# A change to a kernel

A Trainium2 kernel in raw Bass. Each change is traced through the code before it is run; then its result is given, and at the end why.

## The inputs

From the reference program:

~~~python
D_MODEL = 2048
BATCH = 1
SEQ = 256
DEPTH = 1
MIX_WIDTH = D_MODEL
ATTN_WIDTH = MIX_WIDTH // 2
SSM_WIDTH = MIX_WIDTH - ATTN_WIDTH
ATTN_HEAD_DIM = 128
ATTN_HEADS = ATTN_WIDTH // ATTN_HEAD_DIM
MOBA_BLOCK = 256
MOBA_TOPK = 3
Q_CHUNK = 32
SSM_HEAD_DIM = 64
SSM_HEADS = SSM_WIDTH // SSM_HEAD_DIM
SSM_GROUPS = 2
SSM_HEADS_PER_GROUP = SSM_HEADS // SSM_GROUPS
SSM_STATE = 128
SSM_CONV = 4
SSD_CHUNK = 128
XBC_WIDTH = SSM_WIDTH + 2 * SSM_GROUPS * SSM_STATE
IN_COLS = 3 * ATTN_WIDTH + SSM_WIDTH + XBC_WIDTH + SSM_HEADS
SPLIT_POINTS = (ATTN_WIDTH, 2 * ATTN_WIDTH, 3 * ATTN_WIDTH,
                3 * ATTN_WIDTH + SSM_WIDTH, 3 * ATTN_WIDTH + SSM_WIDTH + XBC_WIDTH)
D_FF = 5632
FFN_CONV = 3
EPS = 1e-6
N_META = 16
CONV_W = D_MODEL // 2
N_CONV_GROUPS = 16
CONV_K = 3
RWKV_W = D_MODEL // 2
HEAD_N = 64
N_RWKV_HEADS = RWKV_W // HEAD_N
DECAY_LORA = 96
AAA_LORA = 96
GATE_LORA = 256
FFN_K = 3
RMS_EPS = 1e-6
GN_EPS = 64e-5
DECAY_SCALE = math.exp(-0.5)
def setup_inputs(seed=0):
    out = dict(first_inputs(seed))
    for name, value in second_inputs(seed + 1).items():
        if name != "x":
            out[name + "_2"] = value
    return out
def setup_inputs(seed=0):
    import zlib
    import numpy as np
    out = dict(_drawn_inputs(seed))
    spreads = {}
    factors = {'q_norm_w': 8.0,
     'k_norm_w': 8.0,
     'ssm_norm_w': 3.129,
     'norm2_w': 3.046,
     'ffn_conv_b': 3.011,
     'w_decay_up_2': 126.365,
     'a_up_2': 4.12,
     'a0_2': 3.118,
     'k_k_2': 200.0,
     'k_a_2': 8.184,
     'ln_x_w_2': 200.0,
     'ln_x_b_2': 200.0,
     'meta_tokens_2': 3.142,
     'g_pre_mix_2': 4.021,
     'r_k_2': 7.415,
     'g_post_mix_2': 7.663,
     'g_pre_ffn_2': 5.379,
     'g_post_ffn_2': 7.916,
     'w0_2': 8.0}
    for name, (base, spread) in spreads.items():
        noise = np.random.default_rng([zlib.crc32(name.encode()), seed]).standard_normal(out[name].shape)
        drawn = base * np.exp(spread * noise) if base else spread * noise
        out[name] = __import__('jax').numpy.asarray(drawn.astype(out[name].dtype))
    for name, factor in factors.items():
        out[name] = (out[name] * factor).astype(out[name].dtype)
    return out
~~~

## The kernel

This version passes the check below. Parts that the changes do not touch are left out, as marked.

~~~python
import math
from contextlib import ExitStack
import concourse.bass as bass
from concourse import mybir
ALU = mybir.AluOpType
ACT = mybir.ActivationFunctionType
F32 = mybir.dt.float32
F32R = mybir.dt.float32r
AX_X = mybir.AxisListType.X
P = 128
BIG = 1.0e30
class Semaphores:
# ... lines 13 to 18 left out
class Tally:
    def __init__(self, sem, names, start=0):
        self.sem, self.names, self.start = sem, names.split(), start
    def at(self, name, again=0):
        return self.sem, again * len(self.names) + (self.start + self.names.index(name) + 1)
# ... lines 24 to 37 left out
):
    _, SEQ, D = x.shape
    META = meta_tokens_2.shape[0]
    T1, T2 = SEQ, SEQ + META
    T0 = META
    LEAD = 2
    WARM = 12
# ... lines 45 to 49 left out
    KD = D // P
# ... lines 51 to 74 left out
    S = Semaphores(nc)
# ... lines 76 to 90 left out
    NORM_SIGNALS = dict(sq=4, add=5, ss=1, ms=1, inv=1, rstd=1, hi=16, lo=16)
    HI_NORMS = ("n0", "n1", "n2", "n4")
    def norm_at(name, what, n):
        before = int(name[1]) if what in ("sq", "add", "ss") else HI_NORMS.index(name)
# ... lines 95 to 100 left out
    resid = sb("resid", [P, KD, T2])
    act_hi = sb("act_hi", [P, KD, T2], F32R)
    act_lo = sb("act_lo", [P, KD, T2], F32R)
    ident = sb("ident", [P, P])
    ones = sb("ones", [P, P])
# ... lines 106 to 120 left out
    c_qn = rows_of(q_norm_w, 1)
# ... lines 122 to 149 left out
    def col(c):
        return par[:, c:c + 1]
# ... lines 152 to 159 left out
    M = {}
    for names in (
        [("packs", [NPACK, P], F32), ("x_rows", [2, D], F32), ("meta_rows", [D], F32)],
        [
# ... lines 164 to 166 left out
            ("last_hi", [4, T1], F32R), ("last_lo", [4, T1], F32R), ("out_rows", [2, D], F32),
            ("row_ss", [2, 8], F32),
# ... lines 169 to 172 left out
    M.update(shared([
        ("proj", [45, T1], F32), ("upto", [P], F32), ("causal", [384], F32),
# ... lines 175 to 177 left out
        ("head_r", [4, T1], F32), ("soft", [2, 8], F32),
# ... lines 179 to 212 left out
    proj = M["proj"]
    psum = nc.alloc_psum_tensor("psum", [P, 8, 512], F32)
    y_sq = M["y_sq"][:]
    ones_r, cum_r = M["rows_r"][0:48, 0:P], M["rows_r"][0:48, P:P + T1]
    Z = M["z"]
    Z_A, Z_R, Z_B, Z_K, Z_V = range(5)
    def y_conv(first, n):
        kind = Z_R if first < 4 else Z_K
        return Z[:, kind, first % 4:first % 4 + n, PAD:RT]
# ... lines 222 to 227 stand in the diff
        return Z[:, kind, 2 * q:2 * q + 2]
    def scratch(q):
        return M["low"][:, 0:2] if q else M["bonus"][:, 2:4]
    def over(ap, axis, n):
        wide = ap.unsqueeze(axis)
        shape = list(wide.shape)
# ... lines 234 to 255 left out
    QK = [44 + 6 * n for n in range(4)]
# ... lines 257 to 261 left out
    IN2_COLUMN = dict(b=0, c=1024, h=2048, r=3072, k=4096, v=5120)
# ... lines 263 to 280 left out
    GE = dict(zip(LOOP_IN2, GROUP_END))
# ... lines 282 to 287 left out
    K_SQUARE, K_SUM, K_CLAMP, K_ROOT, R_BEGIN, BONUS, V_BEGIN = ({} for _ in range(7))
# ... lines 289 to 315 left out
    with nc.Block() as block:
        @block.sync
        def _(sp):
            def load(u, slot, src, wide=256):
                if not isinstance(u, int) or u >= NSLOT:
                    sp.wait_ge(S["lo_done"], u - NSLOT + 1)
                dst = raw[:, slot].rearrange("p (r n) -> p r n", r=RK)[:, :, 0:wide]
                sp.dma_start(dst, src).then_inc(landed[slot], 16)
# ... lines 324 to 326 left out
            def half_loads(u, w, first_by_k=False, upper_first=False):
                for half in range(2):
                    by_k = first_by_k and half == 0
                    blocks = 2 * (1 - half if upper_first else half)
                    with sp.Fori(0, 4) as i:
                        for n in range(4):
                            j, b = divmod(n, 2) if by_k else (n % 2, n // 2)
                            load(u + 16 * half + 4 * i + n, n,
                                 w[blocks + j][:, :, bass.ds(512 * i + 256 * b, 256)])
            def x_load(g):
                cs = slice(512 * g, 512 * g + 512)
                for tt in range(2):
                    sp.dma_start(M["x_rows"][:, tt, cs], x[0, P * tt:P * tt + P, cs]) \
                        .then_inc(S[f"x_landed_{g}"], 16)
            x_load(0)
            sp.dma_start(head_par[0:8, 4:6], d_skip.rearrange("a (j b) -> (a j) b", b=2)) \
                .then_inc(S["d_landed"], 16)
            sp.wait_ge(S["packs_cleared"], 1)
            def load_params(first_pack):
                for ap, count, at in rows:
                    done = 0
                    while done < count and ap is not None:
                        pack, row = divmod(at + done, P)
                        k = min(count - done, P - row)
                        if (pack == 0) == first_pack:
                            sem = "first_params" if first_pack else "params_landed"
                            sp.dma_start(M["packs"][row:row + k, pack], ap[done:done + k]) \
                                .then_inc(S[sem], 16)
                            n_param_loads[sem] += 1
                        done += k
# ... lines 357 to 363 left out
            sp.dma_start(M["meta_rows"][0:META], meta_tokens_2).then_inc(S["meta_landed"], 16)
            load_params(False)
            pack, row = divmod(c_mulow, P)
            assert pack > 0
            sp.dma_start(M["packs"][row:row + 2, pack, 0:96],
# ... lines 369 to 371 left out
            sp.dma_start(head_par[0:16, 0:1], dt_bias.rearrange("a h -> h a")) \
                .then_inc(S["heads_landed"], 16)
            sp.dma_start(head_par[0:16, 1:2], a_log.rearrange("a h -> h a")) \
# ... lines 375 to 379 left out
            def rows_load(u, slot, src):
                sp.wait_ge(S["lo_done"], u - NSLOT + 1)
                dst = raw[:, slot].rearrange("p (r n) -> p r n", r=2)
                sp.dma_start(dst, src).then_inc(landed[slot], 16)
            def ffn_loads(name, w_up, w_dn, by_rows):
# ... lines 385 to 388 left out
                def downs(u, i):
                    for d in range(8):
                        w = w_dn[bass.ds(i, 1)][0]
                        if by_rows:
                            g, k = divmod(d, 2)
# ... lines 394 to 396 left out
                if not by_rows:
                    ups(u, 0)
                else:
                    for n in range(12):
                        k, j = divmod(n, 3)
# ... lines 402 to 404 left out
                    sp.wait_ge(*norm_at("n4", "ss", 1))
                    sp.dma_start(g_rows, g_post_ffn_2.unsqueeze(0).to_broadcast([P, D])) \
                        .then_inc(S["low_landed"], 16)
                with sp.Fori(1, FCH) as i:
                    ups(u + 24 * i - 8, i)
                    downs(u + 24 * i + 8, i - 1)
                downs(u + 24 * FCH - 8, FCH - 1)
            ffn_loads("ffn1", w_up1, w_dn1, False)
            u = stream.unit0["in2"]
            load_group(u, w_in2, 6144, 192)
            load_group(u + 4, w_in2, 6336)
            for n, name in enumerate([*FIRST_IN2[2:], *LOOP_IN2]):
# ... lines 417 to 425 stand in the diff
            sp.wait_ge(S["stored"], 128)
        @block.gpsimd
        def _(pool):
            def select(out, in_, pattern, op, fill, base, mult):
                pool.wait_ge(S["made"], made[0])
                pool.affine_select(out=out, in_=in_, pattern=pattern, compare_op=op, fill=fill,
# ... lines 432 to 434 left out
            for t, v in ((ones, 1.0), (ident, 1.0), (halves, 1.0)):
                pool.memset(t[:], v).then_inc(S["made"], 1)
            made[0] += 3
            select(ident[:], ident[:], [[-1, P]], ALU.is_equal, 0.0, 0, 1)
# ... lines 439 to 508 left out
            plus(i32, ident[0:RB, 0:RC], ident[0:RB, RC:2 * RC])
            plus(i32, i32, ident[0:RB, 2 * RC:RB])
            plus(M["ident64"][:], ident[:, 0:64], ident[:, 64:P])
# ... lines 512 to 536 left out
            pool.memset(f_rows, 0.0).then_inc(S["f_cleared"], 1)
        @block.scalar
        def _(act):
            def hi(u, slot):
# ... lines 541 to 544 left out
                act.activation(w_hi[:, slot], raw[:, slot], ACT.Copy).then_inc(S["hi_done"], 1)
            def wait_apart(sem, value):
                act.wait_ge(sem, value)
# ... lines 548 to 559 left out
            def norm_tiles(name, c, sq, d, tc):
                for k in (2 * d, 2 * d + 1):
                    act.activation(act_hi[:, k, tc], resid[:, k, tc], ACT.Identity,
                                   scale=col(c + k)).then_inc(S["norm_hi"], 1)
                if d % 2:
                    square(name, resid, sq, d // 2, tc)
# ... lines 566 to 569 left out
            for g in range(4):
                act.wait_ge(S["x_turned"], 2 * g + 2)
                act.activation(resid[:, 4 * g:4 * g + 4, T0 + P:T2],
                               psum[:, 5 + g % 2 * 2].rearrange("p (k t) -> p k t", t=P),
                               ACT.Copy).then_inc(S["x_copied"], 1)
# ... lines 575 to 577 left out
                for k in range(4 * g, 4 * g + 4):
                    act.activation(act_hi[:, k, TC1], resid[:, k, TC1], ACT.Identity,
                                   scale=col(c_norm1 + k)).then_inc(S["norm_hi"], 1)
            for j in range(4):
                square("n0", resid, M["squares1"], j, TC1)
# ... lines 583 to 589 left out
            def until(slot):
                while now[0] < slot:
                    yield
# ... lines 593 to 639 left out
            def qk_norms():
                for n in range(4):
                    for e in range(2):
                        m = 2 * n + e
                        yield from until(QK[n] - 2 + 3 * e)
# ... lines 645 to 647 left out
                        act.activation(M["head_sq"][:], proj[:, 2 * m:2 * m + 2], ACT.Square) \
                            .then_inc(S["qk_sq"], 1)
                    yield from until(QK[n] + 5)
                    act.wait_ge(S["qk_ms"], 2 * n + 2)
                    act.activation(M["head_r"][:], M["head_r"][:], ACT.Ln).then_inc(S["qk_ln"], 1)
                    act.wait_ge(S["qk_ln"], n + 1)
                    act.activation(M["head_r"][:], M["head_r"][:], ACT.Exp, scale=-0.5) \
                        .then_inc(S["qk_rstd"], 1)
            def z_silus():
                for n in range(4):
                    yield from until(SILU_Z[n])
                    act.wait_ge(S["evicted"], in1_at(Z_G + n) + 1)
                    z = proj[:, 24 + 2 * n:26 + 2 * n]
                    act.activation(z, z, ACT.Silu).then_inc(S["z_silu"], 1)
            def ssm_norm():
                for g in range(2):
# ... lines 664 to 668 left out
                    act.activation(y_sq, proj[:, 32 + 4 * g:36 + 4 * g], ACT.Square) \
# ... lines 670 to 676 left out
                    act.activation(M["ssm_hi"][:, 4 * g:4 * g + 4], proj[:, 32 + 4 * g:36 + 4 * g],
                                   ACT.Copy).then_inc(S["ssm_hi"], 1)
            scale = 128.0 ** -0.5
            def attention():
                for p in range(4):
                    for b in range(2):
                        yield from until(AT[p] + 2 + b)
                        act.wait_ge(S["at_shift"], 2 * p + b + 1)
                        for k, (lo, wide) in enumerate(((0, P), (P, 256))):
                            sc = M["scores"][:, b, lo:lo + wide]
                            act.activation(sc, sc, ACT.Exp, bias=M["soft"][:, b, 2 + k:3 + k],
                                           scale=scale, accum_out=M["soft"][:, b, 4 + k:5 + k]) \
                                .then_inc(S["at_exp"], 1)
                    yield from until(AT[p] + 4)
                    for b in range(2):
                        act.wait_ge(S["at_v_turned"], 2 * p + b + 1)
                        act.activation(M["v_rows"][:, b], psum[:, 6 + b, 0:256], ACT.Copy) \
                            .then_inc(S["at_v"], 1)
                    yield from until(AT[p] + 6)
                    for b in range(2):
                        act.wait_ge(S["at_p_turned"], 2 * p + b + 1)
                        act.activation(M["probs_t"][:, b], psum[:, 6 + b, 0:384], ACT.Copy) \
                            .then_inc(S["at_pt"], 1)
            uo = stream.unit0["out1"]
            def attention_hi():
                for slot, heads_done, t in ((95, 4, slice(0, 4)), (100, 6, slice(4, 6)),
# ... lines 703 to 706 left out
                    act.activation(act_hi[:, 8 + t.start:8 + t.stop, TC1], proj[:, t], ACT.Copy) \
# ... lines 708 to 716 left out
            for d in range(8):
# ... lines 718 to 722 left out
                elif d == 6:
                    act.wait_ge(S["evicted"], g0 + 14)
                    square("n1", resid, M["squares2"], 2, TC1)
            act.wait_ge(S["unit_used"], u + 32)
            for k in range(8, KD):
                act.wait_ge(S["evicted"], g0 + 9 + k // 2)
                act.activation(act_hi[:, k, TC1], resid[:, k, TC1], ACT.Identity,
                               scale=col(c_norm2 + k)).then_inc(S["norm_hi"], 1)
            square("n1", resid, M["squares2"], 3, TC1)
            def ffn(name, norm, lead, cc, cb, vals, ending):
# ... lines 733 to 736 left out
                def first_taps(i, tiles):
                    for t in tiles:
                        c = (44 if t >= 4 else 0) + t % 4
                        how = dict(scale=par[:, bass.ds(4 * i + (c + cc[K1]), 1)])
# ... lines 741 to 748 left out
                def product_hi(i, u_down, dst):
# ... lines 750 to 752 left out
                    act.activation(dst[:], M["ff"][:], ACT.Copy).then_inc(S["ff_ffhi"], 1)
# ... lines 754 to 798 left out
                product_hi(i, None, M["last_hi"])
                for k in range(5, 8):
                    hi(w + 4 + k, k % 4)
                ending(w + 12, g0 + 12 * FCH - 7)
            def norm_on(w, g):
                for d in range(8):
                    hi(w + d, d % 4)
# ... lines 806 to 814 stand in the diff
                    .then_inc(S["row_root"], 1)
                for n in range(8):
                    gg, tt = divmod(n, 2)
                    if n in (0, 2):
                        hi(w + n, n)
                        hi(w + n + 1, n + 1)
                    act.wait_ge(S["last_left"], n + 1)
                    if n >= 4:
                        act.wait_ge(S["f_squared"], n - 3)
                    act.activation(sq_rows[:, n % 4], f_rows[:, tt, 512 * gg:512 * gg + 512],
                                   ACT.Square, accum_out=M["row_ss"][:, tt, gg:gg + 1]) \
                        .then_inc(S["f_squared"], 1)
# ... lines 827 to 832 stand in the diff
            u = stream.unit0["in2"]
            hi_group(u + 4)
            rstd_root("n2", T2)
            hi_group(u + 8)
            low = M["low"]
            def low_out(kind, c, n0):
                for j in range(8):
                    act.wait_ge(S["low_up"], n0 + j + 1)
                    act.activation(Z[:, kind, j, PAD:RT], psum[:, 4 + j % 4, 0:T2], ACT.Sigmoid,
                                   bias=col(c + j)).then_inc(S["low_out"], 1)
# ... lines 843 to 853 left out
            def kk_root(q):
# ... lines 855 to 857 left out
                act.activation(scratch(q), scratch(q), ACT.Exp, scale=-0.5) \
# ... lines 859 to 861 left out
            def decay_exp(dst, src, t, sign):
                act.activation(Z[:, dst, t], Z[:, src, t], ACT.Exp, scale=sign * DECAY) \
# ... lines 864 to 884 left out
            def until(slot):
                while now[0] < slot:
                    yield
# ... lines 888 to 890 left out
            def gn_root(q):
# ... lines 892 to 894 left out
                act.activation(M["t2"][:], M["t2"][:], ACT.Exp, scale=-0.5) \
# ... lines 896 to 908 left out
            def conv_hi(tiles):
                y = y_conv(tiles.start, tiles.stop - tiles.start)
                act.activation(act_hi[:, tiles, TC3], y[:, :, TC3], ACT.Copy) \
# ... lines 912 to 925 left out
            def stage(x, i, st):
                pe_at, dve_at, done_at = rw_pe[x].at, rw_dve[x].at, S[f"rw_scalar_{x}"]
                if st == 1:
                    act.wait_ge(*dve_at("l2_out", i))
                    act.activation(M["l2t"][0:RB], four(4, P), ACT.Copy).then_inc(done_at, 1)
                    act.wait_ge(*pe_at("tbt", i))
                    act.activation(M["b_tok"][0:RB], psum[0:RB, 7, 0:256], ACT.Copy) \
                        .then_inc(done_at, 1)
                elif st == 2:
                    act.wait_ge(*dve_at("p2", i))
                    act.activation(M["l4"][0:RB], four(4, 0), ACT.Copy).then_inc(done_at, 1)
                elif st == 3:
                    act.wait_ge(*dve_at("p3", i))
                    act.activation(M["l8"][0:RB], four(4, 0), ACT.Copy).then_inc(done_at, 1)
                    act.activation(M["rhs"][0:RB, :, 0:64],
                                   psum[0:RB, 4, 256:512].rearrange("p (h k) -> p h k", k=64),
                                   ACT.Copy).then_inc(done_at, 1)
                elif st == 5:
                    act.wait_ge(*dve_at("lp", i))
                    act.activation(M["pn"][0:RB], four(4, P), ACT.Copy).then_inc(done_at, 1)
                    act.activation(M["kv_tok"][0:RB, 1], psum[0:RB, 4, 256:512], ACT.Copy) \
                        .then_inc(done_at, 1)
                elif st == 6:
                    act.wait_ge(*dve_at("t", i))
                    act.activation(M["rhs"][0:RB, :, 64:P],
                                   psum[0:RB, 4, P:P + 256].rearrange("p (h k) -> p h k", k=64),
                                   ACT.Copy).then_inc(done_at, 1)
            for _ in range(PRE):
                serve()
            for g in range(STAGES):
                for x in ((1, 0) if g % 12 < 6 else (0, 1)):
                    if 0 <= g - 6 * x < 72:
                        stage(x, *divmod(g - 6 * x, 12))
# ... lines 959 to 971 left out
            act.activation(act_hi[:, 8:14, TC3], Z[:, Z_A, 0:6, PAD + T0 - LEAD:RT], ACT.Copy) \
# ... lines 973 to 980 left out
            act.activation(act_hi[:, 14:16, TC3], Z[:, Z_A, 6:8, PAD + T0 - LEAD:RT], ACT.Copy) \
# ... lines 982 to 984 left out
            for d in range(8):
# ... lines 986 to 988 left out
                if d == 1:
                    act.activation(head_par[:, 3:4], ones[:, 0:1], ACT.Sqrt) \
# ... lines 991 to 1015 left out
                for k in range(t.start, t.stop):
                    act.activation(mixed[:, k, TC3], mixed[:, k, TC3], ACT.Identity,
                                   scale=col(c_postmix + k)).then_inc(S["mix_scaled"], 1)
# ... lines 1019 to 1023 left out
            for k in (14, 15):
                act.activation(M["mixed"][:, k, TC3], M["mixed"][:, k, TC3], ACT.Identity,
                               scale=col(c_postmix + k)).then_inc(S["mix_scaled"], 1)
            hi(uo + 35, 3)
            u = stream.unit0["ffn2"]
            def tiles_hi(g):
                for k in range(4 * g, 4 * g + 4):
                    act.wait_ge(S["post"], 4 + g if g else k + 1)
                    act.activation(act_hi[:, k, TC3], resid[:, k, TC3], ACT.Identity,
                                   scale=col(c_preffn + k)).then_inc(S["norm_hi"], 1)
# ... lines 1034 to 1059 left out
        def _(dve):
# ... lines 1061 to 1143 left out
            dve.tensor_copy(resid[:, :, 0:T0],
                            psum[:, 4, 0:KD * T0].rearrange("p (k t) -> p k t", t=T0)) \
# ... lines 1146 to 1149 left out
            for n in range(2):
                c = IN1_ORDER[n]
                leave(4 * n + 4, n, proj[:, 2 * c:2 * c + 2], T1)
# ... lines 1153 to 1155 left out
            def until(slot):
                while now[0] < slot:
                    yield
            u, g0 = stream.unit0["out1"], stream.group0["out1"]
            def out1_half(u, b, tiles, next_units):
                leave(u, (g0 + b) % 2, resid[:, tiles, TC1], T1, how="added")
                for k in range(2):
                    lo(next_units + k, 2 * b + k)
            def leave_at(s):
                if s <= IN1_UNITS:
                    n = s // 4 - 1
                    c = IN1_ORDER[n]
                    if c == DT_G:
                        leave(s, n % 2, proj[0:16, 44], T1, 16, single=True)
                    else:
                        leave(s, 2 if n == 2 else n % 2, proj[:, 2 * c:2 * c + 2], T1)
                else:
                    n = (s - IN1_UNITS) // 2 - 1
                    leave(s, (g0 + n) % 2, resid[:, 2 * n:2 * n + 2, TC1], T1, how="added")
            def conv_taps():
                for i in range(6):
                    for k in range(1, 4):
                        yield from until(CV_TAPS[i] + k - 1)
                        for n in (2 * i, 2 * i + 1):
# ... lines 1180 to 1184 left out
                            dve.scalar_tensor_tensor(
                                out=cv, in0=proj[:, 32 + n, 0:T1 - k],
                                scalar=col(c_sconv + 12 * (3 - k) + n), in1=cv, op0=ALU.mult,
# ... lines 1188 to 1190 left out
            def sums_diag(n):
                hb, c = divmod(n, 2)
# ... lines 1193 to 1198 left out
            def segments(n):
                hb, c = divmod(n, 2)
# ... lines 1201 to 1210 left out
            def products(n):
                hb, c = divmod(n, 2)
# ... lines 1213 to 1216 left out
                if c:
# ... lines 1218 to 1220 left out
                    dve.tensor_tensor(c3, e3, over(proj[:, 42 + hb // 2, cs], 1, 4), ALU.mult) \
# ... lines 1222 to 1226 left out
            def plus_skip(hb):
                dve.wait_ge(S["sg_used"], 2 * hb + 2)
                for p in range(2):
                    j = 2 * hb + p
                    dve.scalar_tensor_tensor(
                        out=proj[:, 32 + j], in0=proj[:, 32 + j], scalar=col(c_dskip + j),
                        in1=psum[:, 6 + hb % 2, 256 * p:256 * p + 256], op0=ALU.mult,
                        op1=ALU.add).then_inc(S["y_skip"], 1)
            def ssd():
# ... lines 1236 to 1238 left out
                dve.tensor_scalar(s_[0], proj[0:16, 44], head_par[0:16, 0:1], None, ALU.add) \
# ... lines 1240 to 1249 left out
                for c in range(2):
                    cs = slice(c * CH, c * CH + CH)
                    dve.tensor_tensor_scan(s_[5][:, cs], ones[0:16, 0:CH], s_[4][:, cs], 0.0,
# ... lines 1253 to 1271 left out
                for n in range(4):
                    c, half = divmod(n, 2)
# ... lines 1274 to 1293 left out
                link(dve.tensor_tensor(step[0:48, 2, 0:16], ident[0:48, 0:16], ident[0:48, 32:48],
                                       ALU.add))
                link(dve.tensor_copy(ones_r, ones[0:48]))
# ... lines 1297 to 1304 left out
                    segments(n)
                    if n < 7:
                        sums_diag(n + 1)
                    if n and n % 2 == 0:
                        plus_skip(n // 2 - 1)
                    yield from until(STEP[n] + 2)
                    products(n)
# ... lines 1312 to 1334 stand in the diff
                    dve.wait_ge(S["z_silu"], hb + 1)
                    dve.wait_ge(S["y_skip"], 2 * hb + 2)
                    y = proj[:, 32 + 2 * hb:34 + 2 * hb]
                    dve.tensor_tensor(y, y, proj[:, 24 + 2 * hb:26 + 2 * hb], ALU.mult) \
                        .then_inc(S["y_gated"], 1)
            def ssm_norm():
                for g in range(2):
# ... lines 1342 to 1346 left out
                    for e in range(2):
                        yield from until(YN[g] + 4 + e)
                        dve.wait_ge(S["yn_rstd"], g + 1)
                        for j in (4 * g + 2 * e, 4 * g + 2 * e + 1):
                            dve.scalar_tensor_tensor(
                                out=proj[:, 32 + j], in0=proj[:, 32 + j], scalar=col(c_snorm + j),
# ... lines 1353 to 1357 left out
                    dve.tensor_tensor(M["ssm_lo"][:, t], proj[:, 32 + 4 * g:36 + 4 * g],
                                      M["ssm_hi"][:, t].bitcast(F32), ALU.subtract) \
                        .then_inc(S["ssm_lo"], 1)
            scale = 128.0 ** -0.5
            def attention():
                dve.wait_ge(S["made"], MADE_CAUSAL)
                for p in range(4):
                    for b in range(2):
# ... lines 1366 to 1378 left out
                        dve.tensor_scalar(sf[:, 2:4], sf[:, 0:2], -scale, None, ALU.mult) \
# ... lines 1380 to 1390 left out
            def attention_out():
                for p in range(4):
                    yield from until(AT[p] + 9)
                    for b in range(2):
                        h = 2 * p + b
                        dve.wait_ge(S["at_out"], h + 1)
                        dve.tensor_copy(proj[:, h], psum[:, 6 + b, 0:256]).then_inc(S["at_done"], 1)
            def attention_lo():
                for n, (slot, t) in enumerate(((96, slice(0, 4)), (101, slice(4, 6)),
# ... lines 1400 to 1403 left out
                    dve.tensor_tensor(act_lo[:, up, TC1], proj[:, t],
# ... lines 1405 to 1422 left out
            def ffn(name, norm, lead, cc, vals, by_rows, ending):
# ... lines 1424 to 1452 left out
                def leave_up(v, j):
                    if by_rows and j >= 2:
# ... lines 1455 to 1458 left out
                def leave_down(v, d):
                    leave(v + d + 1, (pair0 + d) % 2, resid[:, 2 * d:2 * d + 2, TC1], T1,
                          how="added")
                def leave_rows(v, g):
                    leave(v + 2 * g + 2, (pair0 + g) % 2, f_rows[:, :, 512 * g:512 * g + 512], 512,
                          how="added")
                def downs_leave(v, d):
                    if not by_rows:
# ... lines 1467 to 1491 left out
                if by_rows:
# ... lines 1493 to 1514 left out
                if by_rows:
# ... lines 1516 to 1538 left out
            def rows_end(w, pair0, leave_down):
                ss = M["row_ss"]
                dve.wait_ge(S["low_landed"], 64)
                for g in range(4):
# ... lines 1543 to 1546 left out
                    for tt in range(2):
                        dve.tensor_tensor(f_rows[:, tt, cs], psum[:, 2 * ((pair0 + g) % 2) + tt],
                                          f_rows[:, tt, cs], ALU.add).then_inc(S["last_left"], 1)
                    if g < 2:
                        lo(w + 13 + 2 * g, 2 * g + 1)
                    if g < 3:
                        dve.wait_ge(S["f_squared"], 2 * g + 2)
                        dve.tensor_tensor(f_rows[:, :, cs], f_rows[:, :, cs],
                                          over(g_rows[:, cs], 1, 2), ALU.mult) \
                            .then_inc(S["f_weighted"], 1)
                    else:
                        dve.wait_ge(S["last_left"], 8)
                        dve.tensor_tensor(fg_last, f_rows[:, :, cs], over(g_rows[:, cs], 1, 2),
                                          ALU.mult).then_inc(S["f_weighted"], 1)
                dve.wait_ge(S["f_squared"], 8)
                link(dve.tensor_reduce(ss[:, :, 4], ss[:, :, 0:4], AX_X, ALU.add))
# ... lines 1563 to 1571 stand in the diff
                    dve.scalar_tensor_tensor(out=M["out_rows"][:, tt, cs], in0=fg,
                                             scalar=ss[:, tt, 6:7], in1=M["out_rows"][:, tt, cs],
                                             op0=ALU.mult, op1=ALU.add) \
                        .then_inc(S["out_copied"], 1)
            ffn("ffn1", "n1", 0, c_fconv, True, False, norm_on)
            norm_pair("n2", c_premix, TC2, 7)
# ... lines 1578 to 1585 left out
            done = [0]
            def did(ins):
                done[0] += 1
                ins.then_inc(S["side_vector"], 1)
            def after_own():
                dve.wait_ge(S["side_vector"], done[0])
# ... lines 1592 to 1601 left out
            def k_to_kk(q):
# ... lines 1603 to 1608 left out
                for j in range(2):
                    dve.tensor_scalar(kkt[:, j], kc[:, j], col(c_kk + 2 * q + j), None,
# ... lines 1611 to 1617 left out
            def k_finish(q):
# ... lines 1619 to 1625 left out
                for j in range(2):
                    dve.tensor_scalar(tmp[:, j], heads(Z_B, q)[:, j], -1.0, col(c_ka + 2 * q + j),
# ... lines 1628 to 1643 left out
            def r_finish(q):
# ... lines 1645 to 1648 left out
                for j in range(2):
                    dve.scalar_tensor_tensor(out=tmp[:, j], in0=rc[:, j],
                                             scalar=col(c_rk + 2 * q + j), in1=kc[:, j],
# ... lines 1652 to 1661 left out
            def v_shift(q):
# ... lines 1663 to 1668 left out
                for j in range(2):
                    dve.scalar_tensor_tensor(
                        out=t[:, j, PAD:RT], in0=tmp[:, j, 0:T2], scalar=col(c_mu + 16 + 2 * q + j),
# ... lines 1672 to 1676 left out
            def at_once(steps):
                for _ in steps:
# ... lines 1679 to 1715 left out
            for _ in range(2):
# ... lines 1717 to 1719 left out
            for _ in range(2):
# ... lines 1721 to 1724 left out
            for _ in range(2):
# ... lines 1726 to 1790 left out
            def until(slot):
                while now[0] < slot:
                    yield
# ... lines 1794 to 1924 left out
                    dve.tensor_tensor(M["tt"][0:RB], four(4, 0), M["pn"][0:RB], ALU.add) \
# ... lines 1926 to 2071 left out
        def _(pe):
# ... lines 2073 to 2131 left out
            pe.transpose(psum[:, 3, 0:P], M["packs"][:, 0], ident[:]).then_inc(S["par_turned"], 1)
# ... lines 2133 to 2174 left out
            def until(slot):
                while now[0] < slot:
                    yield
# ... lines 2178 to 2219 left out
            def ssd():
# ... lines 2221 to 2232 left out
                def xs_turned(n):
# ... lines 2234 to 2237 left out
                    for k in range(4):
                        mm = pe.transpose(psum[:, bank, P * k:P * k + P],
                                          proj[:, 32 + 4 * half + k, c * CH:c * CH + CH], ident[:])
# ... lines 2241 to 2246 left out
                for k, (row, at) in enumerate(((5, 0), (5, P), (3, 0), (3, P), (6, 0))):
                    mm = pe.transpose(psum[:, 4, 16 * k:16 * k + 16], step[0:16, row, at:at + P],
                                      ident[0:16, 0:16])
# ... lines 2250 to 2271 left out
            def qk_norms():
                for n in range(4):
                    for e in range(2):
                        m = 2 * n + e
                        yield from until(QK[n] + 1 + 2 * e)
# ... lines 2277 to 2279 left out
                        pe.matmul(psum[:, 5], ones[:], M["head_sq"][:].rearrange("p a t -> p (a t)"),
                                  start=True, stop=True).then_inc(S["qk_ss"], 1)
            def ssm_norm():
                for g in range(2):
# ... lines 2284 to 2290 left out
                    for k in range(4):
                        mm = pe.matmul(psum[:, 4, 0:T1], ones[:], y_sq[:, k],
                                       start=(k == 0), stop=(k == 3))
                    mm.then_inc(S["yn_ss"], 1)
            def attention():
                for p in range(4):
                    yield from until(AT[p])
                    if p == 0:
                        pe.wait_ge(S["qk_done"], 8)
# ... lines 2300 to 2303 left out
                    for b in range(2):
                        q, k = proj[:, 2 * p + b], proj[:, 2 * p + b + 8]
# ... lines 2306 to 2314 left out
                    for b in range(2):
                        v = proj[:, 16 + 2 * p + b]
                        pe.transpose(psum[:, 6 + b, 0:P], v[:, 0:P], ident[:])
                        pe.transpose(psum[:, 6 + b, P:256], v[:, P:256], ident[:]) \
                            .then_inc(S["at_v_turned"], 1)
                    yield from until(AT[p] + 5)
                    for b in range(2):
# ... lines 2322 to 2324 left out
                        for k in range(3):
                            mm = pe.transpose(psum[:, 6 + b, P * k:P * k + P],
                                              M["scores"][:, b, P * k:P * k + P], ident[:])
# ... lines 2328 to 2348 left out
            def ffn(name, norm, T, tc, by_rows):
                u, g0, n0 = stream.unit0[name], stream.group0[name], chunks_before[name]
                pair0, gp = g0 % 2, by_chunk[name]
                def ups(v, g):
                    for j in range(4):
                        if by_rows and j >= 2:
                            group(v + 4 * j, g + j, (pair0 + j) % 2, slice(T0, T2), T1)
                        else:
                            group(v + 4 * j, g + j, (pair0 + j) % 2, tc, T)
                def downs(v, g, i, hi_, lo_):
                    pe.wait_ge(S["ff_fflo"], i + (n0 + 1))
                    if by_rows:
                        for d in range(8):
                            n, k = divmod(d, 2)
# ... lines 2363 to 2372 left out
                if by_rows:
# ... lines 2374 to 2384 left out
                    for n in range(3, 12):
                        k, j = divmod(n, 3)
                        if j == 0:
                            pe.wait_ge(*norm_at(norm, "lo", 4 * k + 4))
                        if n == 10:
                            pe.wait_ge(S["pre_add"], 3)
                            for t in range(4):
                                mm = pe.matmul(psum[:, 7, 0:T], ones[:], M["squares2"][:, t, 0:T],
# ... lines 2393 to 2397 left out
                    for k in range(4):
                        unit(u + 12 + k, k, 3, act_hi[:, :, T0:T2], act_lo[:, :, T0:T2], 4 * k, T1,
# ... lines 2400 to 2405 left out
                with pe.Fori(1, FCH) as i:
                    ups(u + 24 * i - 8, gp * i - (gp - 4) + g0)
                    downs(u + 24 * i + 8, gp * i - (gp - 8) + g0, i - 1, M["ff_hi"],
                          M["ff_lo"])
                if by_rows:
                    for n in range(8):
                        c, tt = divmod(n, 2)
# ... lines 2413 to 2424 stand in the diff
            group_with_sum("n2", u + 4, g0 + 1, (g0 + 1) % 2, TCS, TS, T_sum=T2)
            low, rk_a = M["low"], Z[:, Z_A]
            def low_up(n0):
                for n in range(n0, n0 + 8):
                    if n >= 4:
                        pe.wait_ge(S["low_out"], n - 3)
                    j = n % 8
# ... lines 2432 to 2470 left out
            def each_tile(done, lhs, rhs_, bank, at, wide=RC):
# ... lines 2472 to 2475 left out
                mm.then_inc(done, 1)
# ... lines 2477 to 2512 left out
            def until(slot):
                while now[0] < slot:
                    yield
# ... lines 2516 to 2552 left out
            def turned(done, q, tt, kind, bank, at):
                for p in range(2):
                    mm = pe.transpose(psum[0:RB, bank, at + P * p:at + P * p + P],
                                      Z[:, kind, 2 * q + p, RB * tt:RB * tt + RB], ident[:])
                mm.then_inc(done, 1)
            def by_head(lhs, rhs, at, wide, start=False, stop=False, chunks=range(3)):
                for p in range(2):
                    for c in chunks:
                        for e in range(2):
                            o = psum[halfp[e], STEP_BANK + c, at + wide * p:at + wide * p + wide]
                            mm = pe.matmul(o, lhs(chunk[c], 2 * p + e), rhs(chunk[c], 2 * p + e),
                                           start=start and p == 0, stop=stop,
                                           skip_group_check=True)
# ... lines 2566 to 2574 left out
            def early(x, i, st, j):
                q, tt = 2 * (i // 3) + x, i % 3
                dve_at, act_at, done = rw_dve[x].at, rw_act[x].at, S[f"rw_tensor_{x}"]
                together = 0 <= j < 6
                if st == 0:
# ... lines 2580 to 2601 left out
                    scores(Z_K, Z_A, 2, AT_KA).then_inc(done, 1)
# ... lines 2603 to 2634 left out
            def late(x, i, st, j):
                q, tt = 2 * (i // 3) + x, i % 3
                dve_at, act_at, done = rw_dve[x].at, rw_act[x].at, S[f"rw_tensor_{x}"]
# ... lines 2638 to 2647 left out
                    each_tile(done, M["tt"], tile_of(RBT[x]), 5, 0)
                    each_tile(done, M["tt"], lambda s, h: b_tok[s, 64 * h:64 * h + 64], 5, AT_TB, 64)
                elif st == 8:
# ... lines 2651 to 2655 left out
                    by_head(rhs_part(0), t_b, AT_MT, 64, False, True).then_inc(done, 1)
                else:
# ... lines 2658 to 2665 left out
                    for p in range(2):
                        for e in range(2):
                            at = AT_Y + RC * p
                            pe.matmul(psum[halfp[e], STEP_BANK + c, at:at + RC], state[halfp[e], p],
                                      ru[halfp[e], p, RC * c:RC * c + RC], start=False, stop=True,
                                      skip_group_check=True)
# ... lines 2672 to 2677 left out
                    mm.then_inc(done, 1)
# ... lines 2679 to 2765 left out
~~~

## The check

Each version is built for the chip and then run in the instruction-level simulator with its race detector on. The run must end, and the outputs must be finite and agree with the reference within bounds. A version can fail by a data race, a semaphore race, a deadlock, NaN or inf, wrong values, a read of memory that it has not written, or a refusal by the build. The simulator fills memory that was never written with NaN and refuses most reads of bytes that still belong to an earlier tile. The race detector takes semaphore waits and drains, with what follows from them, as order. Queue order serves between TensorE's matmuls and transposes, except in the row-tile case below; on another engine it does not order a compute instruction's write after an earlier compute instruction's read, whatever the distance. It also counts as data races, when nothing orders them, two engines on one PSUM bank and 32-partition quadrant, reads included; two matmuls from different row tiles of one tiling mode into one bank and quadrant; and two Pool instructions in which different Q7 cores both read or both write the same 16 partitions, the cores being counted from each operand's start partition. A wait on an engine's compute instruction covers its earlier compute instructions. Most reads of SBUF or PSUM bytes last written under another tensor's name are refused, padding included.

## Change 1, to the kernel above

~~~diff
--- before.py
+++ after.py
@@ -222,6 +222,8 @@
     f_rows = M["mixed"][:].rearrange("p k t -> p (k t)")[:, 0:2 * D] \
         .rearrange("p (b n) -> p b n", b=2)
     g_rows = M["squares2"][:].rearrange("p k t -> p (k t)")[:, 0:D]
+    def row_diag(tt):
+        return sq_rows[:, tt, 0:P]
     fg_last = M["ff"][:].rearrange("p k t -> p (k t)").rearrange("p (b n) -> p b n", b=2)
     sq_rows = M["conv"][:].rearrange("p k t -> p (k t)").rearrange("p (b n) -> p b n", b=4)
     def heads(kind, q):
@@ -417,9 +419,12 @@
                 load_group(u + 8 + 4 * n, w_in2, IN2_COLUMN[name[0]] + 256 * int(name[1]))
             half_loads(stream.unit0["out2"], w_out2, True)
             ffn_loads("ffn2", w_up2, w_dn2, True)
-            for n in range(8):
+            done = dict(out_copied=0, h_copied=5)
+            for n in (0, 1, 2, 4, 3, 5, 7, 6):
                 g, tt = divmod(n, 2)
-                sp.wait_ge(S["out_copied"], n + 1)
+                sem = "h_copied" if 4 <= n < 7 else "out_copied"
+                done[sem] += 1
+                sp.wait_ge(S[sem], done[sem])
                 cs = slice(512 * g, 512 * g + 512)
                 sp.dma_start(out[0, tt * P:tt * P + P, cs], M["out_rows"][:, tt, cs]) \
                     .then_inc(S["stored"], 16)
@@ -806,9 +811,9 @@
                     act.wait_ge(S["evicted"], g + d)
                     norm_tiles("n2", c_premix, M["squares3"], d, TC2)
             def rows_end(w, g):
-                for n in range(8):
+                for n in (0, 1, 2, 3, 7):
                     gg, tt = divmod(n, 2)
-                    act.wait_ge(S["h_turned"], n + 1)
+                    act.wait_ge(S["h_rows"], n + 1)
                     act.activation(M["out_rows"][:, tt, 512 * gg:512 * gg + 512],
                                    psum[:, 4 + n % 4], ACT.Copy).then_inc(S["h_copied"], 1)
                 act.activation(M["row_ss"][:, 0, 7:8], ones[:, 0:1], ACT.Sqrt) \
@@ -827,6 +832,16 @@
                 act.wait_ge(S["row_inv"], 1)
                 act.activation(M["row_ss"][:, :, 6], M["row_ss"][:, :, 6], ACT.Sqrt) \
                     .then_inc(S["row_root"], 1)
+                act.wait_ge(S["row_root"], 2)
+                act.wait_ge(S["f_squared"], 8)
+                for tt in range(2):
+                    act.activation(row_diag(tt), ident[:], ACT.Copy,
+                                   scale=M["row_ss"][:, tt, 6:7]).then_inc(S["row_root"], 1)
+                for n in range(4, 7):
+                    gg, tt = divmod(n, 2)
+                    act.wait_ge(S["h_rows"], n + 5)
+                    act.activation(M["out_rows"][:, tt, 512 * gg:512 * gg + 512],
+                                   psum[:, 4 + n % 4], ACT.Copy).then_inc(S["h_copied"], 1)
             ffn("ffn1", "n1", 0, c_fconv, c_fconvb, True, norm_on)
             act.dma_start(M["w_low"][0:96, 0], w_decay_up_2).then_inc(S["low_landed"], 16)
             act.dma_start(M["w_low"][0:96, 1], a_up_2).then_inc(S["low_landed"], 16)
@@ -1312,23 +1327,30 @@
                 yield from until(STEP[7] + 4)
                 plus_skip(3)
             def qk_norms():
+                def scaled_by(n, e):
+                    m = 2 * n + e
+                    dve.wait_ge(S["qk_rstd"], n + 1)
+                    t = proj[:, 2 * m:2 * m + 2]
+                    dve.scalar_tensor_tensor(out=t, in0=t, scalar=col(c_qn + n // 2),
+                                             in1=M["head_r"][:, 2 * e:2 * e + 2], op0=ALU.mult,
+                                             op1=ALU.mult).then_inc(S["qk_done"], 1)
                 for n in range(4):
                     for e in range(2):
                         m = 2 * n + e
                         yield from until(QK[n] + 2 + 2 * e)
                         dve.wait_ge(S["qk_ss"], m + 1)
+                        if n:
+                            dve.wait_ge(S["qk_done"], 2 * n - 1 + e)
                         dve.tensor_scalar(
                             M["head_r"][:, 2 * e:2 * e + 2].rearrange("p a t -> p (a t)"),
                             psum[:, 5], 1.0 / 128, EPS, ALU.mult, ALU.add) \
                             .then_inc(S["qk_ms"], 1)
-                    for e in range(2):
-                        m = 2 * n + e
-                        yield from until(QK[n] + 7 + e)
-                        dve.wait_ge(S["qk_rstd"], n + 1)
-                        t = proj[:, 2 * m:2 * m + 2]
-                        dve.scalar_tensor_tensor(out=t, in0=t, scalar=col(c_qn + n // 2),
-                                                 in1=M["head_r"][:, 2 * e:2 * e + 2], op0=ALU.mult,
-                                                 op1=ALU.mult).then_inc(S["qk_done"], 1)
+                        if n and e == 0:
+                            scaled_by(n - 1, 1)
+                    yield from until(QK[n] + 7)
+                    scaled_by(n, 0)
+                yield from until(QK[3] + 8)
+                scaled_by(3, 1)
             def gates():
                 for hb in range(4):
                     yield from until(max(SILU_Z[hb] + 2, STEP[2 * hb + 1] + 5))
@@ -1563,9 +1585,9 @@
                 link(dve.tensor_scalar(ss[:, :, 5], ss[:, :, 4], 1.0 / D, EPS, ALU.mult, ALU.add))
                 dve.reciprocal(ss[:, :, 6], ss[:, :, 5]).then_inc(S["row_inv"], 1)
                 dve.wait_ge(S["row_root"], 2)
-                dve.wait_ge(S["h_copied"], 8)
+                dve.wait_ge(S["h_copied"], 5)
                 dve.wait_ge(S["f_weighted"], 4)
-                for n in range(8):
+                for n in (0, 1, 2, 3, 7):
                     g, tt = divmod(n, 2)
                     cs = slice(512 * g, 512 * g + 512)
                     fg = f_rows[:, tt, cs] if g < 3 else fg_last[:, tt]
@@ -2413,12 +2435,24 @@
                         if n >= 4:
                             pe.wait_ge(S["h_copied"], n - 3)
                         for k in range(4):
-                            mm = pe.transpose(psum[:, 4 + n % 4, P * k:P * k + P],
-                                              resid[:, 4 * c + k, T0 + P * tt:T0 + P * tt + P],
-                                              ident[:])
-                        mm.then_inc(S["h_turned"], 1)
+                            mm = pe.matmul(psum[:, 4 + n % 4, P * k:P * k + P],
+                                           resid[:, 4 * c + k, T0 + P * tt:T0 + P * tt + P],
+                                           ident[:], start=k == 0, stop=True, is_transpose=True,
+                                           skip_group_check=True)
+                        mm.then_inc(S["h_rows"], 1)
                 downs(u + 24 * FCH - 8, g0 + gp * FCH - (gp - 4), FCH - 1, M["last_hi"],
                       M["last_lo"])
+                if by_rows:
+                    pe.wait_ge(S["h_copied"], 5)
+                    for _ in range(WARM):
+                        pe.matmul(psum[:, 7, 0:P], ones[:], ident[:], start=True, stop=True)
+                    pe.wait_ge(S["f_weighted"], 4)
+                    for n in range(4, 7):
+                        g, tt = divmod(n, 2)
+                        pe.wait_ge(S["row_root"], tt + 3)
+                        fg = f_rows[:, tt, 512 * g:512 * g + 512] if g < 3 else fg_last[:, tt]
+                        pe.matmul(psum[:, 4 + n % 4], row_diag(tt), fg, start=False, stop=True,
+                                  skip_group_check=True).then_inc(S["h_rows"], 1)
             ffn("ffn1", "n1", T1, TC1, False)
             u, g0 = stream.unit0["in2"], stream.group0["in2"]
             group(u, g0, g0 % 2, TC2, T2, lambda j: norm_at("n2", "lo", 4 * j + 4), m=96, shift=96)
~~~

### Trace

1. The hunks in order.
 - (a) Adds `row_diag(tt)`, a view `sq_rows[:, tt, 0:P]` of `M["conv"]`.
 - (b) Stores are issued in order 0,1,2,4,3,5,7,6, waiting on `out_copied` or `h_copied`.
 - (c) ACT's first copy loop becomes n = 0,1,2,3,7; `h_turned` becomes `h_rows`.
 - (d) ACT adds two diagonal writes (`row_root`) and late copies n = 4..6 from banks 4..6.
 - (e) DVE's q/k scaling by `head_r` is reordered, with `qk_done` waits.
 - (f) DVE's final add covers n = 0,1,2,3,7 after `h_copied` 5.
 - (g) PE's row transposes become `matmul(..., is_transpose=True)` with `start=k == 0`; after the last `downs` come WARM matmuls into bank 7 and three diagonal matmuls accumulating into banks 4..6.

2. Stores (b). `done = dict(out_copied=0, h_copied=5)`. n=0,1,2 wait `out_copied` 1,2,3; n=4 waits `h_copied` 6; n=3 `out_copied` 4; n=5 `h_copied` 7; n=7 `out_copied` 5; n=6 `h_copied` 8. DVE increments `out_copied` for 0,1,2,3,7 as 1..5. ACT increments `h_copied` for 0,1,2,3,7 as 1..5, then 4,5,6 as 6,7,8. Every store meets its own producer. Eight stores give 8·16 = 128, the value in `sp.wait_ge(S["stored"], 128)`.

3. First copies and transposes (c, g). PE n=0..3 fills banks 4..7, `h_rows` 1..4. PE n=4 waits `h_copied` 1, n=5 waits 2, n=6 waits 3, n=7 waits 4; these are ACT's copies of banks 4,5,6,7 in that order, so each bank is empty before it is rewritten. ACT's fifth trip is n=7: it waits `h_rows` 8 and reads bank 4+3 = 7. No cycle: PE's last wait (4) precedes ACT's fifth copy.

4. Do banks 4..6 keep both data and accumulate bits? For n=4, k=0 has start=True. By the Trainium skill's PSUM page, that clears the bits of the whole 2 KiB bank and sets columns 0..127. k=1..3 have start=False on columns whose bits are clear, so they overwrite and set. The same page says an fp32 transpose does set the bit on its outputs; its exception is for bf16 or fp8 output. `resid` is allocated without `F32R` and its `ident` likewise, so this is the fp32 case. All 512 columns then hold the residual with bits set. With start=True on each k, columns 0..383 would have lost their bits; the new start flag avoids that. Operand order is `resid` as lhsT and `ident` as rhs, giving in.T @ identity, which is the skill's form of a transpose.

5. Does anything write banks 4..6 before the diagonal matmuls? The last `downs` is between them. DVE drains it from `psum[:, 2 * ((pair0 + g) % 2) + tt]`, banks 0..3. WARM writes `psum[:, 7, 0:P]`, so its start=True clears bank 7 only. Part of `downs` is left out; its printed drain names only banks 0..3. WARM comes after `h_copied` 5, so ACT's read of bank 7 is over.

6. Diagonal (d). Who still owns `sq_rows`? ACT's squares write it as a discard output; ACT waits `f_squared` 8 before `row_diag`, so the eight writes are complete. ACT waits `row_root` 2: the dummy Sqrt is increment 1 and the real root increment 2, so `row_ss[:, tt, 6:7]` is final. Diagonals are increments 3 and 4. PE n=4 (tt=0) waits 3, n=5 (tt=1) waits 4, n=6 (tt=0) waits 3, all correct. DVE's `row_root` 2 wait still names the root, since one in-order engine makes all increments. Is a per-partition scale on Copy legal? The skill's formula gives scale to every ACTIVATE, and it says Copy sits in every set; its tables page says Copy has special operand handling in the back end without saying that a scale is refused. This remains a small doubt.

7. Diagonal matmul values. lhsT = diag(r) with r[p] in row p, so out[m, n] = r[m]·fg[m, n], added to the residual. This equals DVE's `fg * ss[6] + out_rows`. For n=4,5, g=2, `f_rows[:, tt, 1024:1536]`; for n=6, g=3, `fg_last[:, 0]`. PE waits `f_weighted` 4, which follows DVE's g=3 product and so covers g=2. Shapes are [128,128] by [128,512] into one full bank. The operands are read by VectorE without bitcast, as plain fp32 tiles are. DVE reads the same `fg_last` tile later at tt=1, a read beside reads.

8. Late copies. PE increments `h_rows` 9,10,11; ACT waits n+5 = 9,10,11 and reads banks 4,5,6. While ACT reads bank 4, PE may write bank 5, a different bank. DVE touches `out_rows` only for n = 0,1,2,3,7 while ACT writes n = 4,5,6: disjoint columns or tt. n=6 and n=7 share the column slice but have different tt.

9. Cycle in the tail? PE waits `h_copied` 5 (ACT, early), `f_weighted` 4 (DVE, needs `last_left` and `f_squared`, not the root), `row_root` 3/4 (ACT after `row_inv` from DVE). ACT waits `h_rows` 9 only after issuing the diagonals. DVE waits `row_root` 2 and `h_copied` 5, both before ACT's late copies. No circle.

10. q/k hunk (e). `head_r` halves are 0:2 and 2:4. DVE order: ms(0,0), ms(0,1), scale(0,0) at QK[0]+7, then at QK[1]+2 = QK[0]+8 ms(1,0), scale(0,1), then ms(1,1) at QK[1]+4. ms(1,0) overwrites half 0: its wait `2 * n - 1 + e` = 1 is scale(0,0), the reader of half 0. ms(1,1) waits 2, scale(0,1). Middle n=2: waits 3 and 4 against scale(1,0)=3 and scale(1,1)=4. Last n=3: 5 and 6; then scale(3,0)=7 and scale(3,1)=8 at QK[3]+8. Attention's `qk_done` 8 is met.

11. Can ACT's Ln overwrite half 1 before scale(n,1) reads it? ACT rewrites `head_r` only after `qk_ms` 2(n+1)+2, whose increment is ms(n+1,1), issued after the wait on `qk_done` 2n+2. Closed. Can ms(n+1,0) collide with ACT's Exp of n? It waits `qk_done` 2n+1, which followed `qk_rstd` n+1. Closed. Slots are non-decreasing, and scale(n,1) needs only `qk_rstd` n+1, already met by scale(n,0), so nothing stalls. PE's left-out lines 2277 to 2279 get `qk_ms` no later in DVE's order than before.

12. Weighing: no failing access was found. The riskiest new access is the diagonal matmul onto the transposed residual in banks 4..6; `start=k == 0` with four disjoint column blocks leaves the bits set, and `pe.wait_ge(S["row_root"], tt + 3)` plus `f_weighted` 4 order its operands. Residual doubt lies in the builder's view of a transpose with start=False and of Copy with a tensor scale. The forecast is a pass.

Verdict before the run: it passes the check (chance of passing: 83 in 100).

### Result

The version passed the check. It also gave the right result on a Trainium2 chip.

## Why change 1 passed

A near version failed with a data race:

~~~text
RaceCondition: Single-core race (core 0)
WRITE(head_r) without proper synchronization with prior op READ(head_r) which is DVE instruction #180, but this WRITE is only synchronized with DVE instructions through #179.
[cut]
~~~

From that version to this one:

~~~diff
--- before.py
+++ after.py
@@ -1340,4 +1340,6 @@
                         yield from until(QK[n] + 2 + 2 * e)
                         dve.wait_ge(S["qk_ss"], m + 1)
+                        if n:
+                            dve.wait_ge(S["qk_done"], 2 * n - 1 + e)
                         dve.tensor_scalar(
                             M["head_r"][:, 2 * e:2 * e + 2].rearrange("p a t -> p (a t)"),
@@ -2434,7 +2436,8 @@
                             pe.wait_ge(S["h_copied"], n - 3)
                         for k in range(4):
-                            mm = pe.transpose(psum[:, 4 + n % 4, P * k:P * k + P],
-                                              resid[:, 4 * c + k, T0 + P * tt:T0 + P * tt + P],
-                                              ident[:])
+                            mm = pe.matmul(psum[:, 4 + n % 4, P * k:P * k + P],
+                                           resid[:, 4 * c + k, T0 + P * tt:T0 + P * tt + P],
+                                           ident[:], start=k == 0, stop=True, is_transpose=True,
+                                           skip_group_check=True)
                         mm.then_inc(S["h_rows"], 1)
                 downs(u + 24 * FCH - 8, g0 + gp * FCH - (gp - 4), FCH - 1, M["last_hi"],
~~~

The place most easily broken is `head_r` in the q/k norms. The change moves `scaled_by(n - 1, 1)`, which reads half 2:4, to just after the e=0 `dve.tensor_scalar` of the next n. The e=1 `tensor_scalar` then overwrites that half. Both run on DVE, and the check's stated rule is that queue order on an engine other than TensorE does not order a write after an earlier read.

The line that keeps it right is `dve.wait_ge(S["qk_done"], 2 * n - 1 + e)`. Scalings increment `qk_done` in the order (0,0), (0,1), (1,0) and so on. For n=1 the waits are 1 and 2, and for n=3 they are 5 and 6: each time exactly the previous reader of the half about to be written.

The near version lacks that wait. Its message puts the unordered read of `head_r` at DVE #180 and the write's cover at #179. Likely #179 is the e=0 `tensor_scalar`, #180 is `scaled_by(n - 1, 1)`, and the write is the e=1 `tensor_scalar`; the message names neither instruction nor half. In the kernel before, both scalings came ahead of the next e=0 write, so whatever covered that write covered them too. What supplied that cover is in left-out lines, likely the chain through `qk_ss`.

The trace in hindsight. Steps 10 and 11 decided it: step 10 matches each `qk_done` value (1, 2; 3, 4; 5, 6) to the reader of the half being overwritten, and step 11 builds on those waits. The near run, which lacks all of them, confirms that an overwrite of `head_r` needs such a wait; it does not show that every one of them is needed. The pass settles two doubts left in steps 6 and 12: the build accepts Copy with a tensor scale and a transpose with `start` false. The right result on the chip also supports step 4's reading that the fp32 transposes leave bits on which the diagonal matmuls accumulate. Step 11's remark on PE's `qk_ms` wait and step 5's account of the last `downs` rested partly on left-out lines.

To carry over. When a read of a reused buffer is moved past another instruction on the same DVE queue, recount which wait of the next overwrite covers that read. Cover that reached the old position may stop one instruction short of the new one.
